# A change to a kernel

A Trainium2 kernel in raw Bass. Each change is traced through the code before it is run; then its result is given, and at the end why.

## The inputs

From the reference program:

~~~python
D_MODEL = 1024
BATCH = 1
SEQ = 1024
DEPTH = 1
HEAD_DIM = 64
Q_BLOCK = 128
CONV_WIDTH = 3
CONV_CH = 256
DSA_HEADS = 4
IDX_HEADS = 4
IDX_DIM = 64
DSA_TOPK_MAX = 256
FOX_HEADS = 4
SWA_HEADS = 4
SWA_KV_HEADS = 2
WINDOW = 128
N_BRANCH = 4
BRANCH_WIDTH = 256
D_FF = -(-8 * D_MODEL // (3 * 256)) * 256
RMS_EPS = 1e-6
N_MOD = 6
IN_SIZES = (
    CONV_CH, CONV_CH, CONV_CH,
    DSA_HEADS * HEAD_DIM, HEAD_DIM, HEAD_DIM,
    IDX_HEADS * IDX_DIM, IDX_DIM, IDX_HEADS,
    FOX_HEADS * HEAD_DIM, FOX_HEADS * HEAD_DIM, FOX_HEADS * HEAD_DIM, FOX_HEADS,
    SWA_HEADS * HEAD_DIM, SWA_KV_HEADS * HEAD_DIM, SWA_KV_HEADS * HEAD_DIM,
    N_BRANCH * D_MODEL,
)
IN_WIDTH = sum(IN_SIZES)
kernel_name = "hybrid_gated_parallel_mixers"
_drawn_inputs = setup_inputs
def setup_inputs(seed: int = 0) -> dict:
    key = jax.random.key(seed)
    ks = jax.random.split(key, 16)
    nrm = lambda k, shape, s: jax.random.normal(k, shape, jnp.float32) * s
    return {
        "x": nrm(ks[0], (BATCH, SEQ, D_MODEL), 1.0),
        "c": nrm(ks[1], (BATCH, D_MODEL), 1.0),
        "w_ada": nrm(ks[2], (DEPTH, D_MODEL, N_MOD * D_MODEL), 0.5 * D_MODEL ** -0.5),
        "b_ada": nrm(ks[3], (DEPTH, N_MOD * D_MODEL), 0.02),
        "norm_g": 1.0 + nrm(ks[4], (DEPTH, 4, D_MODEL), 0.05),
        "w_in": nrm(ks[5], (DEPTH, D_MODEL, IN_WIDTH), D_MODEL ** -0.5),
        "conv_w": nrm(ks[6], (DEPTH, CONV_WIDTH, CONV_CH), CONV_WIDTH ** -0.5),
        "fox_bias": 2.0 + nrm(ks[7], (DEPTH, FOX_HEADS), 0.5),
        "swa_sinks": nrm(ks[8], (DEPTH, SWA_HEADS), 0.5),
        "w_branch": nrm(ks[9], (DEPTH, N_BRANCH, BRANCH_WIDTH, D_MODEL), BRANCH_WIDTH ** -0.5),
        "w_o": nrm(ks[10], (DEPTH, D_MODEL, D_MODEL), D_MODEL ** -0.5),
        "w_gate": nrm(ks[11], (DEPTH, D_MODEL, D_FF), D_MODEL ** -0.5),
        "w_up": nrm(ks[12], (DEPTH, D_MODEL, D_FF), D_MODEL ** -0.5),
        "w_down": nrm(ks[13], (DEPTH, D_FF, D_MODEL), D_FF ** -0.5),
    }
def setup_inputs(seed=0):
    import zlib
    import numpy as np
    out = dict(_drawn_inputs(seed))
    spreads = {}
    factors = {'fox_bias': 2.905, 'swa_sinks': 8.0}
    for name, (base, spread) in spreads.items():
        noise = np.random.default_rng([zlib.crc32(name.encode()), seed]).standard_normal(out[name].shape)
        drawn = base * np.exp(spread * noise) if base else spread * noise
        out[name] = __import__('jax').numpy.asarray(drawn.astype(out[name].dtype))
    for name, factor in factors.items():
        out[name] = (out[name] * factor).astype(out[name].dtype)
    return out
~~~

## The kernel

This version passes the check below. Parts that the changes do not touch are left out, as marked.

~~~python
from contextlib import ExitStack, contextmanager
import concourse.bass as bass
from concourse import mybir
F32 = mybir.dt.float32
F32R = mybir.dt.float32r
BF16 = mybir.dt.bfloat16
ALU = mybir.AluOpType
ACT = mybir.ActivationFunctionType
P = 128
D = 1024
L = 1024
KT = D // P
TT = L // P
HALF = 512
HD = 64
HEADS = 4
BW = 256
BT = BW // P
FF = -(-8 * D // (3 * 256)) * 256
FT = FF // P
FG = FT // 2
TOPK = min(256, L // 4)
KB0 = TOPK // P
WINDOW = 128
EPS = 1e-6
SCORE_ROUNDS, SWA_ROUNDS = 3, (5, 7)
BIG = 1e30
TAKEN = -3e38
VD, VF, VS, VWI, VFF = 0, 64, 320, 448, 452
VN = 456
T_IDX, T_CONV, T_FOX, T_SWA, T_AFS = 0, 3, 9, 13, 16
T_DSA = T_AFS + 3 * KT
T_GD = T_DSA + 2
T_WO = T_GD + KT
T_WO2 = T_WO + KT
T_FFN = T_WO2 + KT
GT = (KT + BT) * P
FFN_AT = (0, 1, 3, 5)
FFN_AHEAD = ((1,), (2, 3), (4, 5), (6,))
U_FOX, U_SWA, U_DSA = 0, HEADS * TT, HEADS * TT + TT
O_FOX, O_SWA, O_DSA = 0, 2 * TT, 3 * TT
MIX0 = 1
class Order:
    def __init__(self, eng, sem):
        self.eng, self.sem, self.base, self.k = eng, sem, 0, 0
    def mark(self, ins):
        ins.then_inc(self.sem, 1)
        self.k += 1
    def wait(self):
        self.eng.wait_ge(self.sem, self.base + self.k)
    def then_wait(self, ins):
        self.mark(ins)
        self.wait()
    @contextmanager
    def loop(self, n, per):
        start = self.base + self.k
        with self.eng.Fori(0, n) as i:
            self.base, self.k = start + i * per, 0
            yield i
            assert self.k == per, (self.k, per)
        self.base, self.k = start + n * per, 0
def build(nc, x, w_z, w_v, w_gates, w_o, w_ffn, w_ada, cols, rows, per_head, consts, window_bias, distance, out):
    with ExitStack() as ctx:
        def sb(name, shape, dt=F32):
            return ctx.enter_context(nc.sbuf_tensor(name, shape, dt))
        def sem(name):
            return ctx.enter_context(nc.semaphore(name))
# ... lines 68 to 98 left out
        ps = ctx.enter_context(nc.psum_tensor("ps", [P, 8, HALF], F32))
        ya_dram = nc.dram_tensor("ya_dram", (P, BT, L), F32, kind="Internal").ap()
        key_dram = nc.dram_tensor("key_dram", (HD, 2, L), F32, kind="Internal").ap()
        mix_dram = nc.dram_tensor("mix_dram", (P, KT, L), F32, kind="Internal").ap()
# ... lines 103 to 132 left out
        def y_hi(buf):
            return y_t[:, buf, 0]
        def y_lo(buf):
            return y_t[:, buf, 1]
# ... lines 137 to 155 left out
        rows_of = [slice(0, HD), slice(HD, P)]
        def lo_halves(T):
            return 2 * sum(t < T for t in stack_order)
        s_pack = sem("s_pack")
# ... lines 160 to 182 left out
        s_zf = sem("s_zf")
        s_z_lo = sem("s_z_lo")
# ... lines 185 to 240 left out
        def group_of(u):
            kind, b, h = units[u]
            if kind == "fox":
                return O_FOX + h // 2 * TT + TT - 1 - b, h % 2 == 0, h % 2 == 1
            if kind == "swa":
                return O_SWA + b, True, True
            return O_DSA + TT - 1 - b, h == 0, h == HEADS - 1
        def group_bank(u):
            return ps[:, 2 + group_of(u)[0] % 2, :]
        def group_turned(u, y):
            kind, b, h = units[u]
            src = group_bank(u)[:, BW:2 * BW].rearrange("p (c n) -> p c n", c=BT)
            q = slice(b * P, (b + 1) * P)
            if kind == "fox":
                return y[:, h // 2, q], src[:, 0]
            return y[:, :, q], src
        def window_cols(ap, b):
            v = ap.rearrange("p (h n) -> p h n", h=HEADS)
            return v[:, :, P:2 * P] if b == 0 else v
        def logits_ps(u):
            return ps[:, 4 + 2 * (u % 2):6 + 2 * (u % 2), :].rearrange("p a n -> p (a n)")
        def z_dest(T, half):
            c = slice(half * HALF, (half + 1) * HALF)
            if T < T_FOX:
                return z[:, (0, 1, 2, 3, 0, 2)[T - T_CONV], c], 1.0
            if T < T_AFS:
                return z[:, T - T_SWA, c], HD ** -0.5 if T < T_SWA + 2 else 1.0
            assert False, T
        def wo_place(T):
            dt, half = (T - T_WO) % KT, int(T >= T_WO2)
            return dt, half, 6 * half + dt % 2
        def o_banks(t):
            b = 6 if t > TT // 2 and t % 2 else 4
            return ps[:, b:b + 2, :]
        def stack_scale(T):
            return HD ** -0.5 if stacks[T][0] == "q" and T >= T_FOX else 1.0
        def stack_parts(T):
            _, hi, lo = stacks[T]
            return list(zip(rows_of, hi, lo))
        def score_units(n):
            every = [(b, h) for b in range(KB0, TT) for h in range(HEADS)]
            last = 2 * (T_FOX - T_CONV) - 5
            upto = [len(every) * max(m, 0) // last for m in range(last + 1)] + [len(every)] * 5
            return [(i, *every[i]) for i in range(upto[n - 1] if n else 0, upto[n])]
        def gate_tiles(T):
            return T_AFS <= T < T_DSA or T_GD <= T < T_WO
        def width(T):
            return GT if gate_tiles(T) else D
# ... lines 289 to 292 left out
        def _(sp):
# ... lines 294 to 296 left out
            def ada_load(n, chunk, k):
                if n >= 3:
                    sp.wait_ge(s_ada_used, n - 2)
                sp.dma_start(ada_raw[n % 3], w_ada[chunk, k]).then_inc(s_ada[n % 3], 16)
            def tile_load(T, src, i=0, step=0):
                if T >= 2:
                    sp.wait_ge(s_w_lo, T - 1 + i * step)
                sp.dma_start(raw[:, T % 2, 0:src.shape[-1]], src).then_inc(s_raw[T % 2], 16)
            def x_load(t):
                sp.dma_start(xs[:, t], x[t * P:(t + 1) * P, :]).then_inc(s_xt[t], 16)
# ... lines 307 to 315 left out
            for T in range(T_AFS):
                tile_load(T, w_z[T])
                if T == T_CONV + 2:
                    sp.wait_ge(s_z_lo, lo_halves(T_CONV))
                    for i, place in enumerate((stacks[T_IDX + 2][1][1], stacks[T_IDX + 2][2][1])):
                        sp.dma_start(key_dram[:, i, :], place[rows_of[1]].bitcast(F32)).then_inc(s_key_out, 16)
                if T == T_FOX:
                    for ch in range(BT):
                        sp.wait_ge(s_conv, ch + 1)
                        sp.dma_start(ya_dram[:, ch, :], pt[ch]).then_inc(s_ya_out, 16)
            sp.wait_ge(s_moved[T_FOX + 1], 32)
            sp.dma_start(region_d[:, :], window_bias).then_inc(s_table, 16)
            for j in range(2):
# ... lines 329 to 348 left out
            for k in range(KT):
                for j in range(4):
                    ada_load(2 * KT + 4 * k + j, 2 + j, k)
                T = T_GD + 2 + k
# ... lines 353 to 371 left out
        def _(pe):
            def product(o, a_hi, a_lo, m_hi, m_lo, first, last):
                pe.matmul(o, a_hi, m_hi, start=first, stop=False)
                pe.matmul(o, a_hi, m_lo, start=False, stop=False)
                return pe.matmul(o, a_lo, m_hi, start=False, stop=last)
            def tile_half(o, slot, half, k0=0, n=KT, m_hi=h_hi, m_lo=h_lo, ready=None):
                for k in range(n):
                    if ready is not None:
                        pe.wait_ge(ready, k + 1)
                    w = slice((k0 + k) * P, (k0 + k + 1) * P)
                    c = slice(half * HALF, (half + 1) * HALF)
                    mm = product(o, w_t[:, slot, 0, w], w_t[:, slot, 1, w], m_hi[:, k, c], m_lo[:, k, c],
                                 k == 0, k == n - 1)
                return mm
            def turn_x(t):
                pe.wait_ge(s_norm, t + 1)
                if t >= 2:
                    pe.wait_ge(s_hval, 2 * (t - 1))
                for k in range(KT):
                    mm = pe.transpose(ps[:, 2 * (t % 2) + k // 4, (k % 4) * P:(k % 4 + 1) * P],
                                      xs[:, t, k * P:(k + 1) * P], ident)
                mm.then_inc(s_ht, 1)
            def norm_x1(t):
                pe.wait_ge(s_norm, TT + t + 1)
                pe.wait_ge(s_hval, 2 * TT + max(t - 1, 0))
                if t >= 2:
                    pe.wait_ge(s_hval_act, t - 1)
                for k in range(KT):
                    mm = pe.matmul(ps[:, 2 * (t % 2) + k // 4, (k % 4) * P:(k % 4 + 1) * P],
                                   x1[:, t, k * P:(k + 1) * P], diag[:, t % 2, :], start=True, stop=True)
                mm.then_inc(s_ht, 1)
            pe.wait_ge(s_pack, 48)
            for c in range(2):
                pe.wait_ge(s_ada_used, (c + 1) * KT)
                for k in range(KT):
                    mm = pe.matmul(ps[:, 5, c * KT + k:c * KT + k + 1], ada_sum1[:, c, k * P:(k + 1) * P],
                                   ones[:, 0:1], start=True, stop=True)
            mm.then_inc(s_mod, 1)
            def token_major(t):
                pe.wait_ge(s_h, 2 * (t + 1))
                if t >= 2:
                    pe.wait_ge(s_vn, t - 1)
                c = slice(t * P, (t + 1) * P)
                for k in range(KT):
                    if t == 0 and k == KT // 2:
                        pe.wait_ge(s_vw_lo[1], 1)
                    mm = product(ps[:, 4 + t % 2, 0:VN], h_hi[:, k, c], h_lo[:, k, c], vw_hi[:, k, :],
                                 vw_lo[:, k, :], k == 0, k == KT - 1)
                mm.then_inc(s_v, 1)
# ... lines 421 to 428 left out
            token_major(TT - 1)
            def z_half(T, half):
                e = 2 * T + half
                if half == 0:
                    pe.wait_ge(s_w_lo, T + 1)
                if e >= 2:
                    pe.wait_ge(s_zf, e - 1)
                if T - 1 in stacks:
                    pe.wait_ge(s_z_lo, lo_halves(T - 1) + half + 1)
                tile_half(ps[:, half, :], T % 2, half).then_inc(s_z, 1)
            def z_group(T0, n):
                for T in range(T0, T0 + n):
                    z_half(T, 0)
                    z_half(T, 1)
            def wo_tile(T):
                _, half, bank = wo_place(T)
                pe.wait_ge(s_w_lo, T + 1)
                pe.wait_ge(s_zf, 2 * (T - (T > T_WO)))
                tile_half(ps[:, bank, :], T % 2, half, ready=s_mix_lo if T == T_WO else None).then_inc(s_z, 2)
            def stack_product(o, Tq, keys_of, head, q, k):
                i = head % 2
                keys, keys_lo = keys_of
                queries, hi_rows = stacks[Tq][1][i], rows_of[i]
                pe.matmul(o, queries[:, q], keys[i][:, k], start=True, stop=False)
                return pe.matmul(o, queries[hi_rows, q], keys_lo[hi_rows, k], start=False, stop=True)
            pe.wait_ge(s_hval, 2 * TT)
            z_group(T_IDX, T_CONV - T_IDX)
            for n in range(2 * (T_FOX - T_CONV)):
                z_half(T_CONV + n // 2, n % 2)
                for r, b, h in score_units(n):
                    if r == 0:
                        pe.wait_ge(s_z_lo, lo_halves(T_CONV))
                        for T in range(T_IDX, T_CONV):
                            pe.wait_ge(s_moved[T], 32)
# ... lines 463 to 471 left out
            def forget_sums(h0):
                for j in range(2):
                    pe.wait_ge(s_fu, h0 + j + 1)
                    if h0 == 0:
                        pe.wait_ge(s_relu, r)
                    for c in range(2):
                        mm = pe.matmul(ps[:, 4 + 2 * j + c, :], minus, lg[j][:, c * HALF:(c + 1) * HALF],
                                       start=True, stop=True)
                    mm.then_inc(s_fp, 1)
            def logits(u):
                kind, b, h = units[u]
                if u >= 2:
                    pe.wait_ge(s_lg, u - 1)
                o = logits_ps(u)
                q = slice(b * P, (b + 1) * P)
                if kind == "swa":
                    for hh in range(HEADS):
                        pp = slice((hh // 2) * HD, (hh // 2 + 1) * HD)
                        c0 = 0 if b else P
                        mm = pe.matmul(o[:, hh * 2 * P + c0:(hh + 1) * 2 * P], z[pp, hh % 2, q],
                                       z[pp, 2, (b - 1) * P + c0:(b + 1) * P], start=True, stop=True)
                else:
                    if u == U_DSA + 2:
                        pe.wait_ge(s_moved[T_DSA + 1], 32)
                    if kind == "fox":
                        Tq, keys_of = T_FOX + h // 2, fox_keys[h // 2]
                    else:
                        Tq, keys_of = T_DSA + h // 2, dsa_keys
                    masked = kind == "fox" or b < KB0
                    for c0 in range(0, (b + 1) * P, HALF):
                        c1 = min(c0 + HALF, (b + 1) * P)
                        here = masked and c1 == (b + 1) * P
                        mm = stack_product(o[:, c0:c1], Tq, keys_of, h, q, slice(c0, c1))
                        if here:
                            mm = pe.matmul(o[:, q], ident_b[:, :], tri_b[:, :], start=False, stop=True,
                                           skip_group_check=True)
                mm.then_inc(s_logit, 1)
            def turn(u):
                kind, b, h = units[u]
                if u in (U_FOX, U_DSA):
                    pe.wait_ge(s_z_lo, lo_halves(T_SWA if u == U_FOX else T_GD))
                pe.wait_ge(s_exp, u + 1)
                if u >= 1:
# ... lines 515 to 521 left out
            def values(u):
                kind, b, h = units[u]
                g, first, last = group_of(u)
                pe.wait_ge(s_pt, u + 1)
                if first and g >= 2:
                    pe.wait_ge(s_of, g - 1)
                bank = group_bank(u)
                if kind == "swa":
                    cs = (0, 1) if b else (1,)
                    parts = [(hh, [(2 * hh + c, b - 1 + c, VS + hh // 2 * HD) for c in cs]) for hh in range(HEADS)]
                elif kind == "fox":
                    parts = [(h % 2, [(c, c, VF + h * HD) for c in range(b + 1)])]
                else:
                    parts = [(h, [(c, c, VD) for c in range(b + 1)])]
                for col, terms in parts:
                    for n, (c, block_, v0) in enumerate(terms):
                        mm = pe.matmul(bank[:, col * HD:(col + 1) * HD], pt[u % 2][:, c * P:(c + 1) * P],
                                       vn[:, block_, v0:v0 + HD], start=n == 0, stop=n == len(terms) - 1)
                mm.then_inc(s_pv, 1)
            def turn_out(u):
                g, _, last = group_of(u)
                if not last:
                    return
                pe.wait_ge(s_y_tok, g + 1)
                for c in range(1 if units[u][0] == "fox" else BT):
                    mm = pe.transpose(group_bank(u)[:, BW + c * P:BW + (c + 1) * P],
                                      y_tok[g % 2][:, c * P:(c + 1) * P], ident)
                mm.then_inc(s_turned, 1)
            def attention(u0, n):
                end = u0 + n
                logits(u0)
                logits(u0 + 1)
                for u in range(u0, end):
                    if u + 2 < end:
                        logits(u + 2)
                    turn(u)
                    if u - 2 >= u0:
                        turn_out(u - 2)
                    if u > u0:
                        values(u - 1)
                turn_out(end - 2)
                values(end - 1)
                turn_out(end - 1)
            z_group(T_FOX, 2)
            forget_sums(0)
            z_group(T_FOX + 2, 2)
            pe.wait_ge(s_forget, 2)
            for T in (T_FOX, T_FOX + 2):
                pe.wait_ge(s_moved[T], 32)
            attention(U_FOX, 2 * TT)
            pe.wait_ge(s_pt, 2 * TT)
            z_group(T_SWA, 1)
            forget_sums(2)
            z_group(T_SWA + 1, 2)
            pe.wait_ge(s_forget, 4)
            pe.wait_ge(s_zf, 2 * T_AFS)
            for T in (T_FOX + 1, T_FOX + 3):
                pe.wait_ge(s_moved[T], 32)
            attention(U_FOX + 2 * TT, 2 * TT + TT)
            pe.wait_ge(s_pt, U_DSA)
            pe.wait_ge(s_of, O_DSA)
            def gate_pairs(T0, buf):
                with pe.Fori(0, KT // 2) as i:
                    for j in range(2):
                        pe.wait_ge(s_w_lo, i * 2 + (T0 + j + 1))
                        for half in range(2):
                            pe.wait_ge(s_zf, i * 4 + (2 * (T0 + j) + half - 1))
                            slot = (T0 + j) % 2
                            tile_half(ps[:, half, :], slot, half)
                            tile_half(ps[:, 2 + half, :], slot, half, KT, BT, y_hi(buf), y_lo(buf)) \
                                .then_inc(s_z, 1)
            pe.wait_ge(s_ya, 1)
            gate_pairs(T_AFS, 0)
            gate_pairs(T_AFS + KT, 1)
            pe.wait_ge(s_ys, 1)
            gate_pairs(T_AFS + 2 * KT, 0)
            z_group(T_DSA, T_GD - T_DSA)
            pe.wait_ge(s_moved[T_DSA], 32)
            pe.wait_ge(s_key_in, 64)
            attention(U_DSA, HEADS * TT)
            pe.wait_ge(s_pt, U_DSA + HEADS * TT)
            pe.wait_ge(s_of, O_DSA + TT)
            gate_pairs(T_GD, 1)
            pe.wait_ge(s_ada_used, 6 * KT)
            for j, chunk in ((0, 0), (1, 3)):
                for c in range(2):
                    mm = pe.matmul(ps[:, 4 + 2 * j + c, :], ones, ada_sum2[:, chunk, c * HALF:(c + 1) * HALF],
                                   start=True, stop=True)
            pe.wait_ge(s_zf, 2 * T_WO)
            for c in range(2):
                for k in range(KT):
                    mm = pe.matmul(ps[:, 3, c * KT + k:c * KT + k + 1], ada_sum2[:, 1 + c, k * P:(k + 1) * P],
                                   ones[:, 0:1], start=True, stop=True)
            mm.then_inc(s_mod, 1)
            for T in range(T_WO, T_WO2):
                wo_tile(T)
            pe.wait_ge(s_mod, 4)
            def turn_o(t):
                if t >= 1:
                    pe.wait_ge(s_x1, t if t <= TT // 2 else t - 1)
                for k in range(KT):
                    mm = pe.transpose(o_banks(t)[:, k // 4, (k % 4) * P:(k % 4 + 1) * P],
                                      z[:, k, t * P:(t + 1) * P], ident)
                mm.then_inc(s_ot, 1)
            for dt in range(KT):
                wo_tile(T_WO2 + dt)
                if dt == 0:
                    pe.wait_ge(s_zf, 2 * T_WO2)
                if dt % 2 == 0:
                    turn_o(dt // 2)
                elif dt >= 3:
                    norm_x1((dt - 3) // 2)
            pe.wait_ge(s_zf, 2 * T_FFN)
            turn_o(TT // 2)
            turn_o(TT // 2 + 1)
# ... lines 637 to 641 left out
            with pe.Fori(0, FG) as i:
                for j in range(4):
                    f, up = j // 2, j % 2
                    pe.wait_ge(s_w_lo, i * 6 + (T_FFN + FFN_AT[j] + 1))
                    for half in range(2):
                        if j == 0 and half == 1:
                            pe.wait_ge(s_h, 4 * TT)
                        if f:
# ... lines 650 to 666 left out
        def _(act):
            order = Order(act, act_order)
            def split_hi(T, i=0, step=0, n=None):
                act.wait_ge(s_raw[T % 2], 16 * (T // 2 + 1) + i * (8 * step))
                if T >= 2:
                    act.wait_ge(s_z, 2 * (T - 1) + i * (2 * step))
                n = n or width(T)
                act.activation(w_t[:, T % 2, 0, 0:n], raw[:, T % 2, 0:n], ACT.Copy).then_inc(s_w_hi, 1)
            def z_half(T, half):
                if half == 0:
                    split_hi(T + 1)
                act.wait_ge(s_z, 2 * T + half + 1)
                if T in stacks:
                    c = slice(half * HALF, (half + 1) * HALF)
                    if T == T_FOX and half == 0:
                        act.wait_ge(s_conv, BT)
                    if T == T_FOX + 2 and half == 0:
                        act.wait_ge(s_key_out, 32)
                    for rows_, dst, _ in stack_parts(T):
                        ins = act.activation(dst[rows_, c], ps[rows_, half, :], ACT.Copy, scale=stack_scale(T))
                    ins.then_inc(s_zf, 1)
                    return
                if T == T_CONV + 4 and half == 0:
                    act.wait_ge(s_prod, 1)
                if T == T_CONV + 5 and half == 0:
                    act.wait_ge(s_prod, 2)
                dst, scale = z_dest(T, half)
                act.activation(dst, ps[:, half, :], ACT.Copy, scale=scale).then_inc(s_zf, 1)
            def z_group(T0, n):
                for T in range(T0, T0 + n):
                    z_half(T, 0)
                    z_half(T, 1)
            def h_hi_part(v):
                t, kh = (v // 2) % TT, v % 2
                if v < 2 * TT:
                    act.wait_ge(s_hval, v + 1)
                else:
                    act.wait_ge(s_hval_act if kh else s_hval, t + 1 + (0 if kh else 2 * TT))
                act.activation(h_hi[:, 4 * kh:4 * kh + 4, t * P:(t + 1) * P],
                               h_tmp[:, kh * HALF:(kh + 1) * HALF].rearrange("p (k n) -> p k n", k=4),
                               ACT.Copy).then_inc(s_h_hi, 1)
            def square_sum(src, col, squares):
                order.then_wait(act.activation(squares, src, ACT.Square, accum_out=stat[:, col:col + 1]))
            def banks(b):
                return ps[:, b:b + 2, :].rearrange("p a n -> p (a n)")
            def roots(c0, c1, s):
                act.activation(root[:, c0:c1], stat[:, c0:c1], ACT.Sqrt, scale=1.0 / D,
                               bias=eps[:, 0:1]).then_inc(s, 1)
# ... lines 715 to 717 left out
            def vw_hi_half(i):
                act.wait_ge(s_rawv[i], 16)
                act.activation(vw_hi_flat[:, vw_half[i]], raw_v[:, vw_half[i]], ACT.Copy).then_inc(s_vw_hi, 1)
            def x_root(t):
                act.wait_ge(s_xt[t], 16)
                square_sum(xs[:, t], t, banks(6))
                roots(t, t + 1, s_root)
            def v_out(t):
                act.wait_ge(s_v, t + 1)
                act.activation(vn[:, t, :], ps[:, 4 + t % 2, 0:VN], ACT.Copy).then_inc(s_vn, 1)
# ... lines 728 to 745 left out
            act.activation(lf[:, 1, :], lf[:, 1, :], ACT.Ln, bias=ones[:, 0:1]).then_inc(s_fln, 1)
            z_group(T_IDX, T_CONV - T_IDX)
            for half in range(2 * (T_FOX - T_CONV)):
                z_half(T_CONV + half // 2, half % 2)
                for r, b, h in score_units(half):
                    n = (b + 1) * P
                    act.wait_ge(s_s, r + 1)
                    if r >= 2:
                        act.wait_ge(s_score, r - 1)
                    act.activation(lg[r % 2][:, 0:n], logits_ps(r)[:, 0:n], ACT.Relu).then_inc(s_relu, 1)
            z_group(T_FOX, T_SWA - T_FOX)
            def group_hi(u):
                g, _, last = group_of(u)
                if not last or units[u][0] == "swa":
                    return
                act.wait_ge(s_turned, g + 1)
                dst, src = group_turned(u, y_hi(1))
                act.activation(dst, src, ACT.Copy).then_inc(s_o_hi, 1)
            def exponentials(u):
                kind, b, h = units[u]
                g, first, _ = group_of(u)
                s = u % 2
                act.wait_ge(s_neg, u + 1)
                if first and g >= 4:
                    act.wait_ge(s_y_tok, g - 3)
                if kind == "swa":
                    w = window_cols(lg[s], b)
                    for hh in range(HEADS):
                        act.activation(w[:, hh], w[:, hh], ACT.Exp, bias=neg[:, s, hh:hh + 1],
                                       accum_out=den[:, g % 4, hh:hh + 1])
                    act.activation(sink_e[:, u % 4, :], sink_e[:, u % 4, :], ACT.Exp).then_inc(s_exp, 1)
                else:
                    w = lg[s][:, 0:(b + 1) * P]
                    col = h % 2 if kind == "fox" else h
                    act.activation(w, w, ACT.Exp, bias=neg[:, s, 0:1],
                                   accum_out=den[:, g % 4, col:col + 1]).then_inc(s_exp, 1)
            def attention(u0, n):
                end = u0 + n
                exponentials(u0)
                for u in range(u0, end):
                    kind, b, h = units[u]
                    if u + 1 < end:
                        exponentials(u + 1)
                    act.wait_ge(s_t, u + 1)
                    if u >= u0 + 2:
                        act.wait_ge(s_pv, u - 1)
                    bank = ps[:, 0:2, :].rearrange("p a n -> p (a n)")
                    if kind == "swa":
                        dst, src = window_cols(pt[u % 2], b), window_cols(bank, b)
                    else:
                        dst, src = pt[u % 2][:, 0:(b + 1) * P], bank[:, 0:(b + 1) * P]
                    act.activation(dst, src, ACT.Copy).then_inc(s_pt, 1)
                    if u >= u0 + 2:
                        group_hi(u - 2)
                group_hi(end - 2)
                group_hi(end - 1)
            act.wait_ge(s_ya_out, 16 * BT)
            attention(U_FOX, 2 * TT)
            z_group(T_SWA, T_AFS - T_SWA)
            attention(U_FOX + 2 * TT, 2 * TT + TT)
            act.wait_ge(s_ya_in, 16 * BT)
            act.activation(y_hi(0), ya_back[:, :, :], ACT.Copy).then_inc(s_ya_hi, 1)
            def gate_pairs(T0, m0):
                with act.Fori(0, KT // 2) as i:
                    for j in range(2):
                        T = T0 + j
                        split_hi(T + 1, i, 2, GT)
                        for half in range(2):
                            act.wait_ge(s_z, i * 4 + (2 * T + half + 1))
                            act.wait_ge(s_mix, i * 4 + (MIX0 + m0 + 2 * j + half))
                            act.activation(sig, ps[:, half, :], ACT.Sigmoid)
                            act.activation(prj, ps[:, 2 + half, :], ACT.Copy).then_inc(s_zf, 1)
            gate_pairs(T_AFS, 0)
            act.activation(y_hi(0), y_s, ACT.Copy).then_inc(s_ys_hi, 1)
            gate_pairs(T_AFS + KT, 2 * KT)
            gate_pairs(T_AFS + 2 * KT, 4 * KT)
            z_group(T_DSA, T_GD - T_DSA)
            attention(U_DSA, HEADS * TT)
            gate_pairs(T_GD, 6 * KT)
            for dt in range(KT):
                act.wait_ge(s_mix, MIX0 + 6 * KT + 2 * (dt + 1))
                act.activation(h_hi[:, dt], z[:, dt], ACT.Copy).then_inc(s_mix_hi, 1)
            def wo_tile(T):
                split_hi(T + 1)
                dt, half, bank = wo_place(T)
                act.wait_ge(s_z, 2 * T + 2)
                act.activation(z[:, dt, half * HALF:(half + 1) * HALF], ps[:, bank, :], ACT.Copy).then_inc(s_zf, 2)
            def o_root(t):
                act.wait_ge(s_ot, t + 1)
                square_sum(o_banks(t).rearrange("p a n -> p (a n)"), TT + t, ys[0])
                roots(TT + t, TT + t + 1, s_oroot)
            def x1_root(t):
                act.wait_ge(s_x1, t + 1)
                square_sum(x1[:, t], 2 * TT + t, ys[0])
                roots(2 * TT + t, 2 * TT + t + 1, s_root)
            def h_values(t):
                act.wait_ge(s_ht, TT + t + 1)
                act.wait_ge(s_h, 2 * (TT + t))
                for kk in range(KT // 2, KT):
                    ins = act.activation(h_tmp[:, kk * P:(kk + 1) * P],
                                         ps[:, 2 * (t % 2) + 1, (kk - KT // 2) * P:(kk - KT // 2 + 1) * P],
                                         ACT.Identity, scale=mod_col[:, 3, kk:kk + 1], bias=mod_col[:, 2, kk:kk + 1])
                ins.then_inc(s_hval_act, 1)
            def second_h(t):
                h_values(t)
                h_hi_part(2 * (TT + t))
                h_hi_part(2 * (TT + t) + 1)
# ... lines 853 to 869 left out
            def ffn_group(i, last):
                def split(m):
                    T = T_FFN + m
                    act.wait_ge(s_raw[T % 2], 16 * (T // 2 + 1) + i * 48)
                    if m in (2, 4):
                        dst = y_hi(1)[:, m // 2 - 1, :]
                    else:
                        j = {0: 0, 1: 1, 3: 2, 5: 3, 6: 4}[m]
                        act.wait_ge(s_z, i * 8 + (2 * (T_FFN + j) - 2))
                        dst = w_t[:, (T_FFN + j) % 2, 0, 0:D]
                    act.activation(dst, raw[:, T % 2, 0:D], ACT.Copy).then_inc(s_w_hi, 1)
# ... lines 881 to 906 left out
        def _(pool):
            order = Order(pool, pool_order)
            pool.memset(eps[:, :], EPS).then_inc(s_mix, 1)
            def split_lo(T, i=0, step=0, n=None):
                n = n or width(T)
                pool.wait_ge(s_w_hi, T + 1 + i * step)
                pool.tensor_tensor(w_t[:, T % 2, 1, 0:n], raw[:, T % 2, 0:n],
                                   w_t[:, T % 2, 0, 0:n].bitcast(F32), ALU.subtract).then_inc(s_w_lo, 1)
            def h_lo_part(v):
                pool.wait_ge(s_h_hi, v + 1)
                t, kh = (v // 2) % TT, v % 2
                at = (slice(None), slice(4 * kh, 4 * kh + 4), slice(t * P, (t + 1) * P))
                pool.tensor_tensor(h_lo[at], h_tmp[:, kh * HALF:(kh + 1) * HALF].rearrange("p (k n) -> p k n", k=4),
                                   h_hi[at].bitcast(F32), ALU.subtract).then_inc(s_h, 1)
# ... lines 921 to 929 left out
            def stack_moves(T):
                kind, hi, lo = stacks[T]
                if kind == "k":
                    pool.wait_ge(s_zf, 2 * T + 2)
                    moves = [(hi[i], hi[i], i) for i in range(2)]
                else:
                    pool.wait_ge(s_z_lo, lo_halves(T) + 2)
                    moves = [(hi[0], lo[0], 0), (hi[1], lo[1], 1)] if kind == "q" else [(p, p, 0) for p in (hi[0], lo[0])]
                for dst, src, i in moves:
                    pool.dma_start(dst[rows_of[1 - i]], src[rows_of[i]]).then_inc(s_moved[T], 16)
# ... lines 940 to 943 left out
            def gate_pairs(T0, first):
                with order.loop(KT // 2, 0 if first else 4) as i:
                    for j in range(2):
                        T = T0 + j
                        split_lo(T + 1, i, 2, GT)
                        for half in range(2):
                            c = slice(half * HALF, (half + 1) * HALF)
                            pool.wait_ge(s_zf, i * 4 + (2 * T + half + 1))
                            mix = z[:, i * 2 + j, c]
                            if first:
                                pool.tensor_tensor(mix, sig, prj, ALU.mult).then_inc(s_mix, 1)
                            else:
                                order.then_wait(pool.tensor_tensor(sig, sig, prj, ALU.mult))
                                pool.tensor_tensor(mix, mix, sig, ALU.add).then_inc(s_mix, 1)
# ... lines 958 to 986 left out
            def ffn_group(i, last):
                def split(m):
                    T = T_FFN + m
                    pool.wait_ge(s_w_hi, i * 6 + (T + 1))
                    if m in (2, 4):
                        hi, lo = y_hi(1)[:, m // 2 - 1, :], y_lo(1)[:, m // 2 - 1, :]
                    else:
                        slot = (T_FFN + {0: 0, 1: 1, 3: 2, 5: 3, 6: 4}[m]) % 2
                        hi, lo = w_t[:, slot, 0, 0:D], w_t[:, slot, 1, 0:D]
                    pool.tensor_tensor(lo, raw[:, T % 2, 0:D], hi.bitcast(F32), ALU.subtract).then_inc(s_w_lo, 1)
# ... lines 997 to 1013 left out
        def _(dve):
# ... lines 1015 to 1018 left out
            def ada(n, k, dst):
                dve.wait_ge(s_ada[n % 3], 16 * (n // 3 + 1))
                src, s = ada_raw[n % 3], silu_c[:, k:k + 1]
                if k == 0:
                    ins = dve.tensor_scalar(dst, src, s, None, ALU.mult)
                else:
                    dve.wait_ge(s_ada_used, n - (0 if n < 2 * KT else 3))
                    ins = dve.scalar_tensor_tensor(dst, src, s, dst, ALU.mult, ALU.add)
                ins.then_inc(s_ada_used, 1)
            def normed_x(t):
                dve.wait_ge(s_root, t + 1)
                order.then_wait(dve.reciprocal(rstd[:, t:t + 1], root[:, t:t + 1]))
                dve.tensor_scalar(xs[:, t], xs[:, t], rstd[:, t:t + 1], None, ALU.mult).then_inc(s_norm, 1)
# ... lines 1032 to 1036 left out
            def mod_columns(at, i, g):
                dve.tensor_tensor(mod_col[:, i, :], at[:, 0:KT], bias_col[i], ALU.add)
                order.then_wait(dve.tensor_tensor(mod_col[:, i + 1, :], at[:, KT:2 * KT], bias_col[i + 1], ALU.add))
                return dve.scalar_tensor_tensor(mod_col[:, i + 1, :], mod_col[:, i + 1, :], 1.0, g, ALU.add, ALU.mult)
# ... lines 1041 to 1043 left out
            def make_diag(t, col):
                if t >= 2:
                    dve.wait_ge(s_ht, TT + t - 1)
                dve.tensor_scalar(diag[:, t % 2, :], ident, rstd[:, col:col + 1], None, ALU.mult) \
                   .then_inc(s_norm, 1)
# ... lines 1049 to 1078 left out
            order.then_wait(dve.scalar_tensor_tensor(lf[:, 2, :], lf[:, 0, :], 0.0, lf[:, 1, :], ALU.min,
                                                     ALU.subtract))
            def stack_lo_half(T, half):
                c = slice(half * HALF, (half + 1) * HALF)
                dve.wait_ge(s_zf, 2 * T + half + 1)
                if T == T_FOX + 1 and half == 0:
                    dve.wait_ge(s_moved[T_FOX], 32)
                for rows_, hi, lo in stack_parts(T):
                    ins = dve.scalar_tensor_tensor(lo[rows_, c], ps[rows_, half, :], stack_scale(T),
                                                   hi[rows_, c].bitcast(F32), ALU.mult, ALU.subtract)
                ins.then_inc(s_z_lo, 1)
            def stack_lo(T):
                for half in range(2):
                    stack_lo_half(T, half)
            for T in range(T_IDX, T_CONV):
                stack_lo(T)
            def top_k(blocks, n):
                order.wait()
                for b in blocks:
                    rounds_done[b] += n
                with dve.Fori(0, n):
                    for i, b in enumerate(blocks):
                        dve.max(top8[:, i, :], sc_at[b])
                    dve.drain()
                    for i, b in enumerate(blocks):
                        dve.match_replace(sc_at[b], top8[:, i, :], sc_at[b], TAKEN)
                    dve.drain()
# ... lines 1106 to 1125 left out
            for c in range(BT):
                dve.wait_ge(s_zf, 2 * (T_CONV + 2 * c + 2))
                dve.tensor_tensor(conv_z[:, 2:L + 2], z[:, 2 * c], z[:, 2 * c + 1], ALU.mult).then_inc(s_prod, 1)
                dve.wait_ge(s_prod, c + 1)
# ... lines 1130 to 1134 left out
            for c in range(BT):
                dve.wait_ge(s_zf, 2 * (T_CONV + 5 + c))
                dve.tensor_tensor(pt[c], pt[c], z[:, 2 * c], ALU.mult).then_inc(s_conv, 1)
            def forget_spread(h0):
                for j in range(2):
                    spread = lg[j].rearrange("p (t n) -> p t n", t=TT)
                    dve.tensor_tensor(spread, upper.unsqueeze(1).broadcast_to((P, TT, P)),
                                      fe[:, :, h0 + j:h0 + j + 1].broadcast_to((P, TT, P)), ALU.mult) \
                       .then_inc(s_fu, 1)
            def forget_sums(h0):
                for j in range(2):
                    dve.wait_ge(s_fp, h0 + j + 1)
                    for b in range(TT):
                        src = ps[:, 4 + 2 * j + b // 4, (b % 4) * P:(b % 4 + 1) * P]
                        dst = forget[:, j, b * P:(b + 1) * P]
                        if b == 0:
                            ins = dve.tensor_copy(dst, src)
                        else:
                            ins = dve.tensor_scalar(dst, src, forget[:, j, b * P - 1:b * P], None, ALU.add)
                        if b < TT - 1:
                            order.then_wait(ins)
                    ins.then_inc(s_forget, 1)
                dve.wait_ge(s_forget, h0 + 2)
            def dsa_bias(u):
                _, b, h = units[u]
                n = (b + 1) * P
                slope = 2.0 ** -(HEADS + 1 + h)
                dist = region_d[:, L - n:L]
                if b < KB0:
                    order.mark(dve.tensor_scalar(spare[:, 0:n], dist, slope, None, ALU.mult))
                else:
                    order.mark(dve.scalar_tensor_tensor(spare[:, 0:n], dist, slope, sc_at[b], ALU.mult, ALU.add))
# ... lines 1167 to 1182 left out
            def group_lo(u):
                kind, b, h = units[u]
                g, _, last = group_of(u)
                if not last:
                    return
                if kind == "swa":
                    dve.wait_ge(s_turned, g + 1)
                    dst, src = group_turned(u, y_s)
                    dve.tensor_copy(dst, src).then_inc(s_of, 1)
                else:
                    dve.wait_ge(s_o_hi, (g if kind == "fox" else g - TT) + 1)
                    dst, src = group_turned(u, y_lo(1))
                    hi, _ = group_turned(u, y_hi(1))
                    dve.tensor_tensor(dst, src, hi.bitcast(F32), ALU.subtract).then_inc(s_of, 1)
            def biased(u):
                kind, b, h = units[u]
                s, w = u % 2, (b + 1) * P
                o = logits_ps(u)
                dve.wait_ge(s_logit, u + 1)
                if u >= 2:
                    dve.wait_ge(s_t, u - 1)
                if kind == "swa":
                    for hh in range(HEADS):
                        ins = dve.tensor_tensor_reduce(
                            window_cols(lg[s], b)[:, hh], window_cols(o, b)[:, hh],
                            window_cols(region_d[:, :], b)[:, hh], 1.0, TAKEN, ALU.add, ALU.max,
                            mx[:, s, hh:hh + 1])
                    ins.then_inc(s_lg, 1)
                    dve.wait_ge(s_lg, u + 1)
                    order.then_wait(dve.tensor_tensor(mx[:, s, :], mx[:, s, :], sinks, ALU.max))
                    order.then_wait(dve.tensor_scalar(neg[:, s, :], mx[:, s, :], -1.0, None, ALU.mult))
                    dve.tensor_tensor(sink_e[:, u % 4, :], sinks, neg[:, s, :], ALU.add).then_inc(s_neg, 1)
                    return
                if kind == "dsa":
                    order.wait()
                bias = spare[:, 0:w] if kind == "dsa" else forget[:, h % 2, 0:w]
                dve.tensor_tensor_reduce(lg[s][:, 0:w], o[:, 0:w], bias, 1.0, TAKEN, ALU.add, ALU.max,
                                         mx[:, s, 0:1]).then_inc(s_lg, 1)
                dve.wait_ge(s_lg, u + 1)
                dve.tensor_scalar(neg[:, s, 0:1], mx[:, s, 0:1], -1.0, None, ALU.mult).then_inc(s_neg, 1)
            def attention(u0, n):
                end = u0 + n
                dsa = units[u0][0] == "dsa"
                if dsa:
                    dsa_bias(u0)
                biased(u0)
                for u in range(u0, end):
                    if u + 1 < end:
                        if dsa:
                            dsa_bias(u + 1)
                        biased(u + 1)
                    if u >= u0 + 2:
                        group_norm(u - 2)
                    if u >= u0 + 3:
                        group_lo(u - 3)
                group_norm(end - 2)
                group_lo(end - 3)
                group_norm(end - 1)
                group_lo(end - 2)
                group_lo(end - 1)
            forget_spread(0)
            for T in range(T_FOX, T_SWA):
                stack_lo(T)
                if T == T_FOX + 1:
                    forget_sums(0)
            attention(U_FOX, 2 * TT)
            dve.wait_ge(s_t, 2 * TT)
            forget_spread(2)
            top_k([KB0], SWA_ROUNDS[0])
            forget_sums(2)
            top_k([KB0], SWA_ROUNDS[1])
            dve.wait_ge(s_table, 16)
            attention(U_FOX + 2 * TT, 2 * TT + TT)
            top_k(range(KB0, TT), rounds - rounds_done[KB0])
            top_k(range(KB0 + 1, TT), rounds - rounds_done[TT - 1])
            assert all(n == rounds for n in rounds_done.values())
            for b in range(KB0, TT):
                order.mark(dve.tensor_scalar(sc_at[b], sc_at[b], TAKEN / 2, -BIG, ALU.is_gt, ALU.mult))
            for T in range(T_DSA, T_GD):
                stack_lo(T)
            order.wait()
            dve.wait_ge(s_table, 32)
            dve.wait_ge(s_spill, 16 * KT)
            attention(U_DSA, HEADS * TT)
            for k in range(KT):
                for j in range(4):
                    ada(2 * KT + 4 * k + j, k, ada_sum2[:, j])
            for dt in range(KT):
                dve.wait_ge(s_mix_hi, dt + 1)
                dve.tensor_tensor(h_lo[:, dt], z[:, dt], h_hi[:, dt].bitcast(F32), ALU.subtract).then_inc(s_mix_lo, 1)
            dve.wait_ge(s_rows, 64)
            dve.wait_ge(s_mod, 3)
            for j in range(2):
# ... lines 1276 to 1299 left out
            def y_norm(t):
                dve.wait_ge(s_yroot, t + 1)
                order.then_wait(dve.reciprocal(rstd[:, t:t + 1], root[:, t:t + 1]))
                dve.scalar_tensor_tensor(z[:, t], z[:, t], rstd[:, t:t + 1], g_row[1], ALU.mult, ALU.mult) \
                   .then_inc(s_y_norm, 1)
            def ffn_group(i, last):
# ... lines 1306 to 1311 left out
                for q in range(2 * TT):
# ... lines 1313 to 1315 left out
                    dve.tensor_tensor(dst, ps[:, 4 + q % 4, :], dst, ALU.add).then_inc(s_yf, 1)
                    if last and c and t >= 1:
                        y_norm(t - 1)
            with dve.Fori(0, FG - 1) as i:
# ... lines 1320 to 1325 left out
def _host():
    import numpy as np
    i, j = np.arange(P)[:, None], np.arange(P)[None, :]
    f = np.float32
    consts = np.stack([(i == j).astype(f), np.where(j <= i, 0, -BIG).astype(f), (i <= j).astype(f),
                       np.ones((P, P), f), -np.ones((P, P), f)], 1)
    j = np.arange(2 * P)[None, :]
    dist = i - j + P
    window = np.stack([np.where((dist >= 0) & (dist < WINDOW), -(2.0 ** -(h + 1)) * dist, -BIG)
                       for h in range(HEADS)], 1).astype(f).reshape(P, HEADS * 2 * P)
    distance = -(i + (L - P) - np.arange(L)[None, :]).astype(f)
    return consts, window, distance
def kernel(x, c, w_ada, b_ada, norm_g, w_in, conv_w, fox_bias, swa_sinks, w_branch, w_o, w_gate, w_up, w_down):
# ... lines 1339 to 1349 left out
    def span(a, n=P):
        return list(range(a, a + n))
    def tile(w, columns):
        return w[:, columns].reshape(-1, P, len(columns)).transpose(1, 0, 2).reshape(P, -1)
# ... lines 1354 to 1376 left out
    def column(v):
        return v.reshape(KT, P).T
# ... lines 1379 to 1390 left out
    for name, a in feeds.items():
        a = np.ascontiguousarray(a)
        arrays[f"in_{name}"] = a
        args[name] = nc.dram_tensor(f"in_{name}", a.shape, mybir.dt.from_np(a.dtype), kind="ExternalInput").ap()
    args["out"] = nc.dram_tensor("out", (L, D), F32, kind="ExternalOutput").ap()
# ... lines 1396 to 1399 left out
~~~

## The check

Each version is built for the chip and then run in the instruction-level simulator with its race detector on. The run must end, and the outputs must be finite and agree with the reference within bounds. A version can fail by a data race, a semaphore race, a deadlock, NaN or inf, wrong values, a read of memory that it has not written, or a refusal by the build. The simulator fills memory that was never written with NaN and refuses most reads of bytes that still belong to an earlier tile.

## Change 1, to the kernel above

~~~diff
--- before.py
+++ after.py
@@ -436,10 +436,11 @@
                 if T - 1 in stacks:
                     pe.wait_ge(s_z_lo, lo_halves(T - 1) + half + 1)
                 tile_half(ps[:, half, :], T % 2, half).then_inc(s_z, 1)
-            def z_group(T0, n):
+            def z_group(T0, n, but_one=False):
                 for T in range(T0, T0 + n):
                     z_half(T, 0)
-                    z_half(T, 1)
+                    if not (but_one and T == T0 + n - 1):
+                        z_half(T, 1)
             def wo_tile(T):
                 _, half, bank = wo_place(T)
                 pe.wait_ge(s_w_lo, T + 1)
@@ -549,8 +550,6 @@
                 mm.then_inc(s_turned, 1)
             def attention(u0, n):
                 end = u0 + n
-                logits(u0)
-                logits(u0 + 1)
                 for u in range(u0, end):
                     if u + 2 < end:
                         logits(u + 2)
@@ -564,19 +563,25 @@
                 turn_out(end - 1)
             z_group(T_FOX, 2)
             forget_sums(0)
-            z_group(T_FOX + 2, 2)
+            z_group(T_FOX + 2, 2, True)
             pe.wait_ge(s_forget, 2)
             for T in (T_FOX, T_FOX + 2):
                 pe.wait_ge(s_moved[T], 32)
+            logits(U_FOX)
+            logits(U_FOX + 1)
+            z_half(T_SWA - 1, 1)
             attention(U_FOX, 2 * TT)
             pe.wait_ge(s_pt, 2 * TT)
             z_group(T_SWA, 1)
             forget_sums(2)
-            z_group(T_SWA + 1, 2)
+            z_group(T_SWA + 1, 2, True)
             pe.wait_ge(s_forget, 4)
-            pe.wait_ge(s_zf, 2 * T_AFS)
             for T in (T_FOX + 1, T_FOX + 3):
                 pe.wait_ge(s_moved[T], 32)
+            logits(U_FOX + 2 * TT)
+            logits(U_FOX + 2 * TT + 1)
+            z_half(T_AFS - 1, 1)
+            pe.wait_ge(s_zf, 2 * T_AFS)
             attention(U_FOX + 2 * TT, 2 * TT + TT)
             pe.wait_ge(s_pt, U_DSA)
             pe.wait_ge(s_of, O_DSA)
@@ -595,9 +600,12 @@
             gate_pairs(T_AFS + KT, 1)
             pe.wait_ge(s_ys, 1)
             gate_pairs(T_AFS + 2 * KT, 0)
-            z_group(T_DSA, T_GD - T_DSA)
+            z_group(T_DSA, T_GD - T_DSA, True)
             pe.wait_ge(s_moved[T_DSA], 32)
             pe.wait_ge(s_key_in, 64)
+            logits(U_DSA)
+            logits(U_DSA + 1)
+            z_half(T_GD - 1, 1)
             attention(U_DSA, HEADS * TT)
             pe.wait_ge(s_pt, U_DSA + HEADS * TT)
             pe.wait_ge(s_of, O_DSA + TT)
@@ -692,10 +700,11 @@
                     act.wait_ge(s_prod, 2)
                 dst, scale = z_dest(T, half)
                 act.activation(dst, ps[:, half, :], ACT.Copy, scale=scale).then_inc(s_zf, 1)
-            def z_group(T0, n):
+            def z_group(T0, n, but_one=False):
                 for T in range(T0, T0 + n):
                     z_half(T, 0)
-                    z_half(T, 1)
+                    if not (but_one and T == T0 + n - 1):
+                        z_half(T, 1)
             def h_hi_part(v):
                 t, kh = (v // 2) % TT, v % 2
                 if v < 2 * TT:
@@ -753,7 +762,7 @@
                     if r >= 2:
                         act.wait_ge(s_score, r - 1)
                     act.activation(lg[r % 2][:, 0:n], logits_ps(r)[:, 0:n], ACT.Relu).then_inc(s_relu, 1)
-            z_group(T_FOX, T_SWA - T_FOX)
+            z_group(T_FOX, T_SWA - T_FOX, True)
             def group_hi(u):
                 g, _, last = group_of(u)
                 if not last or units[u][0] == "swa":
@@ -781,7 +790,6 @@
                                    accum_out=den[:, g % 4, col:col + 1]).then_inc(s_exp, 1)
             def attention(u0, n):
                 end = u0 + n
-                exponentials(u0)
                 for u in range(u0, end):
                     kind, b, h = units[u]
                     if u + 1 < end:
@@ -799,9 +807,13 @@
                         group_hi(u - 2)
                 group_hi(end - 2)
                 group_hi(end - 1)
+            exponentials(U_FOX)
+            z_half(T_SWA - 1, 1)
             act.wait_ge(s_ya_out, 16 * BT)
             attention(U_FOX, 2 * TT)
-            z_group(T_SWA, T_AFS - T_SWA)
+            z_group(T_SWA, T_AFS - T_SWA, True)
+            exponentials(U_FOX + 2 * TT)
+            z_half(T_AFS - 1, 1)
             attention(U_FOX + 2 * TT, 2 * TT + TT)
             act.wait_ge(s_ya_in, 16 * BT)
             act.activation(y_hi(0), ya_back[:, :, :], ACT.Copy).then_inc(s_ya_hi, 1)
@@ -819,7 +831,9 @@
             act.activation(y_hi(0), y_s, ACT.Copy).then_inc(s_ys_hi, 1)
             gate_pairs(T_AFS + KT, 2 * KT)
             gate_pairs(T_AFS + 2 * KT, 4 * KT)
-            z_group(T_DSA, T_GD - T_DSA)
+            z_group(T_DSA, T_GD - T_DSA, True)
+            exponentials(U_DSA)
+            z_half(T_GD - 1, 1)
             attention(U_DSA, HEADS * TT)
             gate_pairs(T_GD, 6 * KT)
             for dt in range(KT):
@@ -1223,9 +1237,6 @@
             def attention(u0, n):
                 end = u0 + n
                 dsa = units[u0][0] == "dsa"
-                if dsa:
-                    dsa_bias(u0)
-                biased(u0)
                 for u in range(u0, end):
                     if u + 1 < end:
                         if dsa:
@@ -1242,7 +1253,10 @@
                 group_lo(end - 1)
             forget_spread(0)
             for T in range(T_FOX, T_SWA):
-                stack_lo(T)
+                stack_lo_half(T, 0)
+                if T == T_SWA - 1:
+                    biased(U_FOX)
+                stack_lo_half(T, 1)
                 if T == T_FOX + 1:
                     forget_sums(0)
             attention(U_FOX, 2 * TT)
@@ -1252,17 +1266,21 @@
             forget_sums(2)
             top_k([KB0], SWA_ROUNDS[1])
             dve.wait_ge(s_table, 16)
+            biased(U_FOX + 2 * TT)
             attention(U_FOX + 2 * TT, 2 * TT + TT)
             top_k(range(KB0, TT), rounds - rounds_done[KB0])
             top_k(range(KB0 + 1, TT), rounds - rounds_done[TT - 1])
             assert all(n == rounds for n in rounds_done.values())
             for b in range(KB0, TT):
                 order.mark(dve.tensor_scalar(sc_at[b], sc_at[b], TAKEN / 2, -BIG, ALU.is_gt, ALU.mult))
-            for T in range(T_DSA, T_GD):
-                stack_lo(T)
+            stack_lo(T_DSA)
+            stack_lo_half(T_GD - 1, 0)
             order.wait()
             dve.wait_ge(s_table, 32)
             dve.wait_ge(s_spill, 16 * KT)
+            dsa_bias(U_DSA)
+            biased(U_DSA)
+            stack_lo_half(T_GD - 1, 1)
             attention(U_DSA, HEADS * TT)
             for k in range(KT):
                 for j in range(4):
~~~

### Trace

1. The diff, hunk by hunk.
- PE `z_group`: a new flag `but_one` drops half 1 of the last tile (bank 1, `s_z`).
- PE `attention`: `logits(u0)` and `logits(u0 + 1)` are removed.
- PE sequence: in each of three phases the two `logits` calls (banks 4-7, `s_lg`, `s_logit`) come before the deferred `z_half` of T=12, 15 or 41. The wait `s_zf >= 2 * T_AFS` moves below `z_half(15, 1)`.
- ACT `z_group`: the same flag. The first fox group uses it.
- ACT `attention`: `exponentials(u0)` is removed.
- ACT sequence: `exponentials(u0)` then the deferred `z_half`. For U_FOX both sit above `act.wait_ge(s_ya_out, 16 * BT)`.
- DVE `attention`: `dsa_bias(u0)` and `biased(u0)` are removed.
- DVE sequence: `biased` is called before `stack_lo_half(12, 1)`, after the `s_table >= 16` wait, and before `stack_lo_half(41, 1)`.
- No buffer, shape or operand is new.

2. Constants: T_FOX=9, T_SWA=13, T_AFS=16, T_DSA=40, T_GD=42, U_DSA=40, BT=2. The units are fox 0-31, swa 32-39 and dsa 40-71. `group_lo` confirms this: dsa group 24 waits `s_o_hi >= 24 - 8 + 1 = 17`, after 16 fox groups.

3. Fox phase: does the new order form a wait cycle?
- PE `z_half(12, 0)` brings `s_z` to 25. PE then waits `s_forget >= 2` and `s_moved[9]`, `s_moved[11] >= 32`.
- `s_forget` comes from DVE `forget_sums(0)` after T=10, which needs only `s_fp`.
- For kind "k", `stack_moves(11)` waits `s_zf >= 24`, which is ACT's copy of tile 11 half 1. That copy precedes the deferred half.
- `logits(0)` and `logits(1)` have no `s_lg` wait.
- DVE `biased(0)` waits `s_logit >= 1`, and ACT `exponentials(0)` waits `s_neg >= 1`.
- PE `z_half(12, 1)` has e=25. It waits `s_zf >= 24` and, since tile 11 is a stack, `s_z_lo >= lo_halves(11) + 2`. Both come before `biased(0)` and `exponentials(0)` in their queues.
- ACT then waits `s_z >= 26`, and DVE waits `s_zf >= 26`.
- The chain has no cycle among the printed lines. The Pool sequence that calls `stack_moves` is left out.

4. Fox phase: are the operands of the early logits complete?
- `logits(0)` uses `Tq = T_FOX + h // 2` and `fox_keys[h // 2]`. The first attention covers `2 * TT` units behind waits on `s_moved[9]` and `s_moved[11]`, so the tiles are 9 and 11.
- `stack_product` reads `queries[:, q]`, `keys[i][:, k]` and `keys_lo[hi_rows, k]`. The queries and hi keys are covered by the two `s_moved` waits.
- `keys_lo` is written by DVE in `stack_lo_half(11, half)`. The move of a "k" tile waits only on `s_zf`, so `s_moved[11]` says nothing about lo.

5. What orders the lo keys of tile 11 before `logits(0)`?
- Before the change, `z_half(12, 0)` waited `s_z_lo >= lo_halves(11) + 1` and `z_half(12, 1)` waited `lo_halves(11) + 2`. Both came before the logits.
- Now only the first wait precedes them. It covers columns 0:512 of tile 11's lo. Half 1, columns 512:1024, is not covered until `z_half(12, 1)`, which is issued after both logits.
- `s_forget >= 2` is raised after T=10, before `stack_lo_half(11, ...)` in DVE order, so it covers nothing of tile 11.
- `s_moved[9]` waits `lo_halves(9) + 2` only. `s_moved[11]` follows ACT's hi copy, which is what starts DVE's write, not what ends it.

6. Which columns do units 0 and 1 read?
- The `units` list is left out, but `group_of` fixes it. The fox group is `O_FOX + h // 2 * TT + TT - 1 - b`.
- The waits `s_y_tok >= g + 1`, `s_turned >= g + 1` and `s_of >= g - 1` count groups in issue order. So unit 0 is in group 0, which gives b = 7.
- Then `c0` runs over 0 and 512, with `c1` = 512 and 1024. The second chunk reads `keys_lo[hi_rows, 512:1024]`.
- That tile 11 is of kind "k" follows from four fox tiles for 256 query and 256 key columns. `Tq` covers tiles 9 and 10, which leaves 11 and 12 as keys.
- The PE read of tile 11's lo half 1 therefore has no semaphore path from DVE's `stack_lo_half(11, 1)`. This is an unordered write and read of SBUF.
- In time DVE will probably finish during the 24 matmuls of `z_half(12, 0)`. The ordering edge is still missing.

7. Is there an indirect path?
- `z_half(12, 0)` also waits `s_w_lo >= 13` from Pool's `split_lo(12)`. That needs ACT's `split_hi(12)`, issued inside ACT `z_half(11, 0)`, so it comes earlier than the write in question.
- It waits `s_zf >= 23`, which is ACT's work only.
- `stack_moves(10)` waits lo of tile 10 only. If Pool orders it before `stack_moves(11)`, that still reaches no further than tile 10.
- No printed wait ahead of `logits(1)` reaches `lo_halves(11) + 2`, and the gap stays open.

8. `exponentials(0)` above the `s_ya_out` wait. It writes `lg[0]` and `den`. The DMAs on `s_ya_out` read `pt[ch]`, and the `pt` copies in `attention` remain below the wait. DVE's `biased(0)` wrote `lg[0]` without that wait before the change too, which fits `lg` being separate from `pt`.

9. Second phase, units 16 and 17, now above `s_zf >= 32`.
- They read tiles 10 and 12, with `s_moved[10]` and `s_moved[12]` waited.
- The lo of tile 12 is covered by `z_half(13, 1)`, which waits `lo_halves(12) + 2`.
- Banks 4-7 are freed by `s_forget >= 4` and by `s_lg >= 15` and `16`.
- `turn(16)` writes banks 0-1 only after the moved `s_zf >= 32` wait. The swa logits read `z` later still. This phase closes.

10. DSA phase.
- `logits(40)` and `logits(41)` wait `s_moved[40] >= 32` and `s_key_in >= 64`. The wait on `s_moved[41]` sits at `u == U_DSA + 2`, so the first two units use heads 0 and 1 on tile 40.
- `stack_moves(40)` waits `lo_halves(40) + 2`, which DVE's `stack_lo(T_DSA)` supplies before `biased(40)`.
- `logits(42)` needs `s_moved[41]`, which needs `stack_lo_half(41, 1)`. That needs ACT's copy after `exponentials(40)`, which needs `biased(40)` and `s_logit >= 41`. All of these are issued earlier, so nothing blocks.
- `turn` waits `s_z_lo >= lo_halves(T_GD)` at U_DSA, and `lo_halves(T_SWA)` at U_FOX, which frees bank 1. The rest of `turn` is left out.

11. PSUM banks. The deferred halves write bank 1 while DVE reads banks 4-5 in `biased`, so the banks are distinct. ACT's and DVE's reads of bank 1 remain chained by `s_zf`.

12. Weighing. No deadlock appears, and the second and DSA phases close on named waits. The first fault met is in the fox phase: `logits(0)` reads the lo keys of tile 11, columns 512:1024, with no wait on `s_z_lo >= lo_halves(11) + 2`. The edge is missing on every schedule, though the bytes probably arrive in time. The forecast is a data race between DVE's `stack_lo_half(11, 1)` and the PE matmul in `stack_product`.

Verdict before the run: it fails with a data race (chance of passing: 10 in 100).

### Result

The version failed with a data race.

~~~text
RaceCondition: Single-core race (core 0)
READ(stack_a_49) without proper synchronization with prior op WRITE(stack_a_49) which is DVE instruction #211, but this READ is only synchronized with DVE instructions through #210.
Prior Instruction I-7066 : DVE TensorScalarPtr wait:S[s_zf]>=24 out=[dt.float32r@stack_a_49_set+2560:[[4096, 64], [1, 512]]] in=[dt.float32@ps_set+512:[[4096, 64], [1, 512]], 1, dt.float32@y_t_set+5632:[[8192, 64], [1, 512]]] op0=AluOpType.mult reverse0=False op1=AluOpType.subtract reverse1=False apply_transpose=False is_tensor_scalar_addr=False is_scalar_tensor_tensor=True is_tensor_tensor_scan=False negate_second_output=False 
Current Instruction I-1490 :  PE Matmult out=[dt.float32@ps_set+2560:[[4096, 128], [1, 512]]] in=[dt.float32r@stack_a_49_set+2560:[[4096, 64], [1, 512]], dt.float32r@stack_a_49_set+896:[[4096, 64], [1, 128]]] start_tensor_calc=False stop_tensor_calc=True tile_size=(64, 128) tile_position=(0, 0) 
~~~

## Trying a fix

Step 5 found this fault: the Matmult I-1490 reads `stack_a_49` at 2560, the half written by DVE #211 (I-7066, `s_zf` >= 24), synchronized only through #210. The early fox logits need `s_z_lo >= lo_halves(T_FOX + 2) + 2`; a wait there keeps the deferral. Steps 9 and 10 clear the other phases.

~~~diff
--- before.py
+++ after.py
@@ -568,4 +568,5 @@
             for T in (T_FOX, T_FOX + 2):
                 pe.wait_ge(s_moved[T], 32)
+            pe.wait_ge(s_z_lo, lo_halves(T_FOX + 2) + 2)
             logits(U_FOX)
             logits(U_FOX + 1)
~~~

The wait orders both lo halves of tile 11 before `logits(U_FOX)`. It cannot block: `stack_lo_half(11, 1)` needs only `s_zf >= 24`, raised before the deferred half, and DVE reaches it before `biased(U_FOX)`. All counted increments come from DVE in order. The remaining risk is a second race behind the first, in buffers whose allocation or loads are left out, such as those touched earlier in the DSA phase. That risk looks small. Chance of passing: 88 in 100.

The patched version passed the check.

The run confirms that the wait ends the reported race and that no second fault or deadlock shows in the simulator; the patched version was not run on a chip. It is a cure, and all three deferrals stay. It gives up one overlap: the first chunk of `logits(U_FOX)`, columns 0:512, now waits for tile 11's lo half 1 too. By the printed code a wait inside `logits`, before the chunk at `c0` = 512, would also serve, but that version was not run. The count in the patch rests on `stack_order`, whose lines are left out; it is the same count that `z_half(12, 1)` waits for.

## Why change 1 failed

The rule comes from the Trainium skill, "Trainium Architecture — The Big Picture": engines run in parallel and synchronize only through semaphores. Before the change, the bank wait inside `z_half(12, 1)` also protected the lo keys.

On a chip, PE could read stale lo keys, although the 24 matmuls and the DMA behind `s_moved[11]` likely hide it (not run).

The trace in hindsight. The forecast was right. Steps 5 and 6 decided it. Step 6 inferred b = 7 and the kind "k" of tile 11 without the left-out `units` and `stacks`; the message's offsets confirm b = 7 (896 = 7 × 128) and fit lo keys of 1024 columns. Steps 3 and 7 rested on the left-out Pool sequence, step 8 on an inference that `lg` and `pt` are separate, and step 10 on the unit order and part of `turn`. The patched version keeps those lines and passes, which settles for the simulator only that no fault shows there.

To carry over. When a block of instructions is deferred past a consumer on the same engine, list the waits inside that block and check which of the consumer's operands they were covering. A wait placed to free a PSUM bank can also be the only ordering for SBUF data written by the instruction that frees it.
